# A change to a kernel

A Trainium2 kernel in raw Bass. Each change is traced through the code before it is run; then its result is given, and at the end why.

## The inputs

From the reference program:

~~~python
D_MODEL = 1024
BATCH = 1
SEQ = 1024
DEPTH = 1
DEC_BATCH = 8
DEC_SEQ = 16
PAST_LEN = 256
CHUNK = 64
N_META = 16
Q_BLOCK = 128
RWKV_HEAD_DIM = 64
RWKV_WIDTH = D_MODEL // 2
RWKV_HEADS = RWKV_WIDTH // RWKV_HEAD_DIM
DECAY_LORA = 64
AAA_LORA = 64
GATE_LORA = 128
DECAY_SCALE = 0.6065306597126334
V_HEAD = 64
MLA_WIDTH = D_MODEL - RWKV_WIDTH
MLA_HEADS = MLA_WIDTH // V_HEAD
Q_LORA = 384
KV_LORA = 256
QK_NOPE = 64
QK_ROPE = 32
ATTN_SCALE = (QK_NOPE + QK_ROPE) ** -0.5
ROPE_THETA = 10000.0
MIX_WIDTH = RWKV_WIDTH + MLA_WIDTH
C_RWKV = 3 * RWKV_WIDTH + DECAY_LORA + AAA_LORA + GATE_LORA
C_MLA = Q_LORA + KV_LORA + QK_ROPE
C_IN = C_RWKV + C_MLA
D_FF = 4 * D_MODEL
LN_EPS = 1e-5
RMS_EPS = 1e-6
GN_EPS = 64e-5
DEEPNORM_ALPHA = (2.0 * DEPTH) ** 0.25
DEEPNORM_BETA = (8.0 * DEPTH) ** -0.25
NEG_INF = -1e30
kernel_name = 'hymba_rwkv7_mla_streaming_encoder_step'
~~~

The reference program's inputs, by name, type and shape:

~~~text
x_prompt: float32 [1, 1024, 1024]
x_sample: float32 [8, 16, 1024]
cache_mla_latent: float32 [1, 8, 256, 256]
cache_mla_rope: float32 [1, 8, 256, 32]
state_rwkv: float32 [1, 8, 8, 64, 64]
state_shift: float32 [1, 8, 1, 1792]
meta_tokens: float32 [16, 1024]
ln_in_g: float32 [1024]
ln_in_b: float32 [1024]
w_in: float32 [1, 1024, 2464]
mu_shift: float32 [1, 1792]
w_decay_up: float32 [1, 64, 512]
decay_base: float32 [1, 512]
w_aaa_up: float32 [1, 64, 512]
aaa_base: float32 [1, 512]
w_gate_up: float32 [1, 128, 512]
k_k: float32 [1, 512]
k_a: float32 [1, 512]
r_k: float32 [1, 512]
gn_g: float32 [1, 512]
gn_b: float32 [1, 512]
q_norm_g: float32 [1, 384]
w_qb: float32 [1, 384, 768]
kv_norm_g: float32 [1, 256]
w_kvb: float32 [1, 256, 1024]
mla_out_g: float32 [1, 512]
w_out: float32 [1, 1024, 1024]
ln1_g: float32 [1, 1024]
ln1_b: float32 [1, 1024]
w_up: float32 [1, 1024, 4096]
w_down: float32 [1, 4096, 1024]
ln2_g: float32 [1, 1024]
ln2_b: float32 [1, 1024]
~~~

## The kernel

This version passes the check below. Parts that the changes do not touch are left out, as marked.

~~~python
from contextlib import ExitStack
import numpy as np
import concourse.bass as bass
from concourse import mybir
F32 = mybir.dt.float32
F32R = mybir.dt.float32r
I32 = mybir.dt.int32
ALU = mybir.AluOpType
ACT = mybir.ActivationFunctionType
X = mybir.AxisListType.X
P = 128
D = 1024
KD = D // P
META = 16
SEQ = 1024
DEC_B, DEC_T = 8, 16
PAST = 256
SAMPLE = DEC_B * DEC_T
PROMPT = META + SEQ
TOKENS = PROMPT + SAMPLE
HEADS, HD = 8, 64
W = HEADS * HD
PAIRS = HEADS // 2
LORA = 64
C_RWKV = 3 * W + 2 * LORA + P
Q_LORA, KV_LORA, ROPE, NOPE = 384, 256, 32, 64
C_IN = C_RWKV + Q_LORA + KV_LORA + ROPE
QH = NOPE + ROPE
D_FF = 4 * D
ALPHA = 2.0 ** 0.25
LN_EPS, RMS_EPS, GN_EPS = 1e-5, 1e-6, 64e-5
DECAY = 0.6065306597126334
SCALE = QH ** -0.5
RSQRT_SEED = 0x5F3759DF
TILES = [(0, META)] + [(META + P * i, P) for i in range(SEQ // P + 1)]
LAST = len(TILES) - 1
class Semaphores:
    def __init__(self, nc, all_, prefix):
        self.nc, self.all, self.prefix, self.known = nc, all_, prefix, {}
    def __call__(self, name):
        if name not in self.known:
            self.known[name] = self.nc.alloc_semaphore(name=self.prefix + name)
            self.all.append(self.known[name])
        return self.known[name]
class Steps:
    def __init__(self, eng, sem):
        self.eng, self.sem, self.n = eng, sem, 0
    def __call__(self, ins):
        self.n += 1
        ins.then_inc(self.sem, 1)
        self.eng.wait_ge(self.sem, self.n)
def rsqrt(dve, step, y, x, t):
    step(dve.tensor_scalar(t.bitcast(I32), x.bitcast(I32), 1, None, ALU.arith_shift_right))
    step(dve.tensor_scalar(y.bitcast(I32), t.bitcast(I32), -1.0, float(RSQRT_SEED), ALU.mult, ALU.add))
    for _ in range(3):
        step(dve.tensor_tensor(t, y, y, ALU.mult))
        step(dve.scalar_tensor_tensor(t, t, -0.5, x, ALU.mult, ALU.mult))
        step(dve.scalar_tensor_tensor(y, t, 1.5, y, ALU.add, ALU.mult))
def layer_norm_stats(dve, step, x, st, mv, rs, t, n):
    step(dve.bn_stats(st[0:n, 0:6], x[:, 0:512]))
    step(dve.bn_stats(st[0:n, 6:12], x[:, 512:1024]))
    step(dve.bn_aggr(mv[0:n, 0:2], st[0:n, 0:12]))
    step(dve.tensor_scalar(mv[0:n, 1:2], mv[0:n, 1:2], LN_EPS, None, ALU.add))
    rsqrt(dve, step, rs[0:n, 0:1], mv[0:n, 1:2], t[0:n, 0:1])
def spin(pe, out, w, moving, times):
    for _ in range(times):
        pe.matmul(out, w, moving, start=True, stop=True)
def bcast(row, n=P):
# ... lines 69 to 78 stand in the diff
    seq = []
    for w in range(NW):
        seq.append((0, w))
        if w < NW - 2:
            seq.append((1, w))
    seq += [(1, w) for w in range(NW) if (1, w) not in seq]
    return seq
FIRST = first_pair()
def turned_after(c, w):
    return (c, w) == (1, 0) if w == 0 else c == 0 and w + 1 < NW
def phase_project(nc, io, M):
    with ExitStack() as ctx:
        def sb(name, shape, dt=F32):
            return ctx.enter_context(nc.sbuf_tensor(name, shape, dt))
        S = Semaphores(nc, io["semaphores"], "a_")
        x = [M["ring"][:, i, :] for i in range(RING)]
        g_row, b_row = M["ring"][:, 4, :], M["ring"][:, 5, :]
        rows_early = [M["pr0"], M["pr"]]
# ... lines 97 to 103 stand in the diff
        out = [sb(f"a_o{i}", [P, CH]) for i in range(4)]
        zero = sb("a_zero", [N_CH, CH])
        pT = [ctx.enter_context(nc.psum_tensor(f"a_pT{i}", [P, 4, P], F32)) for i in range(4)]
        pO = [ctx.enter_context(nc.psum_tensor(f"a_pO{i}", [P, 512], F32)) for i in range(4)]
        w_in = io["w_in"][0].rearrange("(k p) n -> p k n", p=P)
        block = ctx.enter_context(nc.Block())
# ... lines 110 to 116 stand in the diff
                return io["meta_tokens"]
            if i == LAST:
                return io["x_sample"].rearrange("b t d -> (b t) d")
            return io["x_prompt"][0, P * (i - 1):P * i, :]
        @block.sync
        def _(sp):
            def load_x(w):
                if w >= RING:
                    sp.wait_ge(S("h_transposed"), 2 * (w - RING) + 2)
                    sp.wait_ge(S(f"h_stored{w % RING}"), 16 * (w // RING))
                sp.dma_start(x[w % RING][0:tokens(w)[1], :], x_rows(w)).then_inc(S(f"x_landed{w % RING}"), 16)
            def load_w(c, slot):
                sp.dma_start(w_raw[slot][:, :, :], w_in[:, :, bass.ds(c * CH, CH)]).then_inc(S(f"w_landed{slot}"), 16)
# ... lines 130 to 156 stand in the diff
                    sp.wait_ge(S("h_transposed"), 2 * NW)
                    for s in range(RING):
                        sp.wait_ge(S(f"h_stored{s}"), 16 * len(range(s, NW, RING)))
                sp.wait_ge(S("w_lo"), N_CH - 1 + i)
                sp.dma_start(rows_early[i][0:n, 0:C_RWKV], io["p"][1 + t0:1 + t0 + n, 0:C_RWKV])\
                  .then_inc(S(f"early_landed{i}"), 16)
                sp.dma_start(past_early[i][0:n, 0:C_RWKV], io["p"][t0:t0 + n, 0:C_RWKV]).then_inc(S(f"early_landed{i}"), 16)
            load_x(0)
            sp.dma_start(g_row[:, :], bcast(io["ln_in_g"])).then_inc(S("gb_landed"), 16)
            sp.dma_start(b_row[:, :], bcast(io["ln_in_b"])).then_inc(S("gb_landed"), 16)
            load_w(0, 0)
            sp.dma_start(ident[:, :], io["ident"]).then_inc(S("ident_landed"), 16)
            load_x(1)
            load_x(2)
            load_w(1, 1)
            load_x(3)
            sp.wait_ge(S("zero_set"), 1)
            sp.dma_start(io["p"][0].rearrange("(c n) -> c n", n=CH), zero[:, :]).then_inc(S("zero_stored"), 16)
# ... lines 175 to 185 stand in the diff
                pair(2 * j, True)
            pair(N_CH - 2, False)
            sp.wait_ge(S("zero_stored"), 16)
# ... lines 189 to 194 stand in the diff
            pool.memset(zero[:, :], 0.0).then_inc(S("zero_set"), 1)
            for w in range(NW):
                t0, n = tokens(w)
                pool.wait_ge(S("h_ready"), w + 1)
                pool.dma_start(io["h"][t0:t0 + n, :], x[w % RING][0:n, :]).then_inc(S(f"h_stored{w % RING}"), 16)
            for s in range(RING):
                pool.wait_ge(S(f"h_stored{s}"), 16 * len(range(s, NW, RING)))
        @block.scalar
        def _(act):
            def w_high(c, slot):
                act.wait_ge(S(f"w_landed{slot}"), (c - slot) * 8 + 16)
                act.activation(w_hi[slot][:, :, :], w_raw[slot][:, :, :], ACT.Copy).then_inc(S("w_hi"), 1)
            def h_high(w):
# ... lines 208 to 233 stand in the diff
                    w_high(2, 0)
            with act.Fori(1, N_CH // 2 - 1) as j:
                pair(2 * j, True)
            pair(N_CH - 2, False)
        @block.vector
        def _(dve):
            step = Steps(dve, S("dve_step"))
            def w_low(c, slot):
                dve.wait_ge(S("w_hi"), c + 1)
                dve.tensor_tensor(w_lo[slot][:, :, :], w_raw[slot][:, :, :], w_hi[slot][:, :, :].bitcast(F32),
                                  ALU.subtract).then_inc(S("w_lo"), 1)
            def moments(batch):
                w0, w1 = batch
                for w in range(w0, w1):
                    n, t = tokens(w)[1], w - w0
                    dve.wait_ge(S(f"x_landed{w % RING}"), 16 * (w // RING + 1))
                    step(dve.bn_stats(stats[0:n, t, 0:6], x[w % RING][0:n, 0:512]))
                    step(dve.bn_stats(stats[0:n, t, 6:12], x[w % RING][0:n, 512:1024]))
                    step(dve.bn_aggr(mean[0:n, t, 0:2], stats[0:n, t, 0:12]))
            def scales(batch):
                w0, w1 = batch
                n, m = max(tokens(w)[1] for w in range(w0, w1)), w1 - w0
                step(dve.tensor_scalar(mean[0:n, 0:m, 1], mean[0:n, 0:m, 1], LN_EPS, None, ALU.add))
                rsqrt(dve, step, rstd[0:n, 0:m], mean[0:n, 0:m, 1], tmp[0:n, 0:m])
            def norm(w, t):
                n, h = tokens(w)[1], x[w % RING]
                if w == 0:
                    dve.wait_ge(S("gb_landed"), 32)
                step(dve.scalar_tensor_tensor(h[0:n, :], h[0:n, :], mean[0:n, t, 0:1], g_row[0:n, :],
                                              ALU.subtract, ALU.mult))
                dve.scalar_tensor_tensor(h[0:n, :], h[0:n, :], rstd[0:n, t:t + 1], b_row[0:n, :], ALU.mult, ALU.add)\
# ... lines 265 to 270 stand in the diff
                    dve.tensor_tensor(at, pT[2 * (w % 2) + b][:, :, 0:n],
                                      hT[0][:, 4 * b:4 * b + 4, COLS[w]:COLS[w] + n].bitcast(F32), ALU.subtract)\
                       .then_inc(S("h_lo"), 1)
            moments(BATCHES[0])
            scales(BATCHES[0])
            norm(0, 0)
            moments(BATCHES[1])
            w_low(0, 0)
            h_low(0)
            w_low(1, 1)
            scales(BATCHES[1])
            norm(1, 0)
            for batch in BATCHES[2:]:
                w0, w1 = batch
                moments(batch)
                h_low(w0 - 1)
                scales(batch)
                norm(w0, 0)
                norm(w0 + 1, 1)
                h_low(w0)
            h_low(NW - 1)
            w_low(2, 0)
            with dve.Fori(1, N_CH // 2 - 1) as j:
                w_low(2 * j + 1, 1)
                w_low(2 * j + 2, 0)
            w_low(N_CH - 1, 1)
            dve.wait_ge(S("weights_landed"), 16 * len(mix_loads(io, M)))
            for i in range(EARLY):
                n = TILES[i][1]
                p_, past = rows_early[i][0:n, 0:C_RWKV], past_early[i][0:n, 0:C_RWKV]
                dve.wait_ge(S(f"early_landed{i}"), 32)
                step(dve.tensor_tensor(past, past, p_, ALU.subtract))
                step(dve.tensor_tensor(past, past, M["mu"][0:n, :], ALU.mult))
# ... lines 304 to 319 stand in the diff
                parts = [(hT[0], w_hi[half]), (hT[0], w_lo[half]), (hT[1], w_hi[half])]
                for a, (h, wt) in enumerate(parts):
                    for k in range(KD):
                        last = pe.matmul(pO[slot][0:n, 0:CH], h[:, k, at], wt[:, k, :],
                                         start=(a == 0 and k == 0), stop=(a == 2 and k == KD - 1))
                last.then_inc(S("p_filled"), 1)
            def pair(c, more):
                for half in range(2):
# ... lines 328 to 334 stand in the diff
            turn(0)
# ... lines 336 to 345 stand in the diff
                pair(2 * j, True)
            pair(N_CH - 2, False)
BLK = 3
N_BLK = (SEQ + SAMPLE) // (BLK * P)
N_TILE = BLK * N_BLK
NT = BLK * P
NF = D_FF // P
N_UNIT = NF * N_BLK
RAW = 4
def phase_mlp(nc, io):
    with ExitStack() as ctx:
        def sb(name, shape, dt=F32):
            return ctx.enter_context(nc.sbuf_tensor(name, shape, dt))
        S = Semaphores(nc, io["semaphores"], "c_")
        ident = sb("c_ident", [P, P])
        rows = {n: sb(f"c_{n}", [P, D]) for n in ("ln1_g", "ln1_b", "ln2_g", "ln2_b")}
        mix = [sb(f"c_mix{i}", [P, D]) for i in range(3)]
        res = [sb(f"c_res{b}", [P, BLK, D]) for b in range(N_BLK)]
        zT_hi = [sb(f"c_zT_hi{i}", [P, KD, NT], F32R) for i in range(2)]
        zT_lo = [sb(f"c_zT_lo{i}", [P, KD, NT], F32R) for i in range(2)]
        raw = [sb(f"c_raw{i}", [P, D]) for i in range(RAW)]
        wo_hi, wo_lo = sb("c_wo_hi", [P, KD, D], F32R), sb("c_wo_lo", [P, KD, D], F32R)
        relu = [sb(f"c_relu{i}", [P, NT]) for i in range(2)]
        hid = [sb(f"c_hid{i}", [P, NT]) for i in range(2)]
        hid_hi = [sb(f"c_hh{i}", [P, NT], F32R) for i in range(2)]
        hid_lo = [sb(f"c_hl{i}", [P, NT], F32R) for i in range(2)]
        stats, tmp = sb("c_st", [P, BLK, 12]), sb("c_t", [P, BLK])
        mean, rstd = sb("c_mv", [P, BLK, 2]), sb("c_rs", [P, BLK])
        pY = [ctx.enter_context(nc.psum_tensor(f"c_pY{i}", [P, 512], F32)) for i in range(2 * BLK)]
        pU = [ctx.enter_context(nc.psum_tensor(f"c_pU{i}", [P, 512], F32)) for i in range(2)]
        w_up = io["w_up"][0].rearrange("(k p) n -> p k n", p=P)
        w_out, w_down = io["w_out"][0], io["w_down"][0]
        row_raw, up_raw = raw[0:2], [raw[2 + i][:, :].rearrange("p (k n) -> p k n", k=KD) for i in range(2)]
        row_hi, row_lo = [wo_hi[:, i, :] for i in range(2)], [wo_lo[:, i, :] for i in range(2)]
        up_hi = [wo_hi[:, 2 + i, :].rearrange("p (k n) -> p k n", k=KD) for i in range(2)]
        up_lo = [wo_lo[:, 2 + i, :].rearrange("p (k n) -> p k n", k=KD) for i in range(2)]
        LAST_WO_SHARED = 3
        LATE = 4
        spare_hi, spare_lo = (z[0][:, :, :].rearrange("p k n -> p (k n)") for z in (zT_hi, zT_lo))
        row_hi, row_lo = (rows_ + [z[:, D * i:D * (i + 1)] for i in range(2)]
                          for rows_, z in ((row_hi, spare_hi), (row_lo, spare_lo)))
        hid_hi, hid_lo = ([h[:, :] for h in hid_] + [z[:, 2 * D + NT * i:2 * D + NT * (i + 1)] for i in range(2)]
                          for hid_, z in ((hid_hi, spare_hi), (hid_lo, spare_lo)))
        block = ctx.enter_context(nc.Block())
        def y_rows(T):
            if T == SEQ // P:
                return io["o_y_s"].rearrange("b t d -> (b t) d")
            return io["o_y_p"][0, P * T:P * (T + 1), :]
        def slot_of(U):
            return U % 2 if U < N_UNIT - 2 else 2 + U % 2
        def of(T):
            return res[T // BLK][:, T % BLK, :]
        def zT_at(q):
            n, t, k4 = q // 2 // BLK, q // 2 % BLK, 4 * (q % 2)
            return n % 2, slice(k4, k4 + 4), slice(P * t, P * (t + 1))
        def turned(T, h1=False):
            q = 2 * (T + (N_TILE if h1 else 0))
            return (q, q + 1)
        @block.sync
        def _(sp):
            def load_mix(T):
                if T >= 3:
                    sp.wait_ge(S("turned"), 2 * (T - 2))
                sp.dma_start(mix[T % 3][:, :], io["mix"][P * T:P * (T + 1), :]).then_inc(S(f"mix_landed{T % 3}"), 16)
            def load_out(k):
                if k >= RAW:
                    sp.wait_ge(S("wo_lo"), k - RAW + 1)
                sp.dma_start(raw[k % RAW][:, :], w_out[P * k:P * (k + 1), :]).then_inc(S(f"wo_landed{k % RAW}"), 16)
            def load_h(T):
                sp.dma_start(of(T), io["h"][META + P * T:META + P * (T + 1), :]).then_inc(S(f"h_landed{T}"), 16)
            def load_norm(n):
                sp.dma_start(rows[n][:, :], bcast(io[n])).then_inc(S(f"{n}_landed"), 16)
            def load_row(U):
                f, slot = U % NF, U % 2
                if U < 2:
                    sp.wait_ge(S("wo_lo"), KD - RAW + slot + 1)
                else:
                    sp.wait_ge(S("row_lo"), U - 1)
                sp.dma_start(row_raw[slot][:, :], w_down[P * f:P * (f + 1), :]).then_inc(S(f"row_landed{slot}"), 16)
            def load_up(U):
                f, slot = U % NF, U % 2
                if U < 2:
                    sp.wait_ge(S("wo_lo"), KD - RAW + 2 + slot + 1)
                else:
                    sp.wait_ge(S("up_lo"), U - 1)
                sp.dma_start(up_raw[slot], w_up[:, :, P * f:P * (f + 1)]).then_inc(S(f"up_landed{slot}"), 16)
# ... lines 432 to 471 left out
        def _(pool):
            scaled = [0]
            def scale(T, kind):
# ... lines 475 to 477 left out
                g = rows["ln1_g" if kind == "h1" else "ln2_g"]
                scaled[0] += 1
                pool.tensor_tensor(of(T), of(T), g[:, :], ALU.mult).then_inc(S("scaled"), 1)
            def shift(T, kind):
# ... lines 482 to 484 left out
                b = rows["ln1_b" if kind == "h1" else "ln2_b"]
# ... lines 486 to 512 left out
        def _(act):
# ... lines 514 to 522 left out
            def row_high(U):
                slot = U % 2
                act.wait_ge(S(f"row_landed{slot}"), 16 * (U // 2 + 1))
# ... lines 526 to 529 left out
                act.activation(row_hi[slot_of(U)], row_raw[slot][:, :], ACT.Copy).then_inc(S("row_hi"), 1)
            def up_high(U):
                slot = U % 2
                act.wait_ge(S(f"up_landed{slot}"), 16 * (U // 2 + 1))
# ... lines 534 to 537 left out
                act.activation(up_hi[slot], up_raw[slot], ACT.Copy).then_inc(S("up_hi"), 1)
# ... lines 539 to 580 left out
        def _(dve):
# ... lines 582 to 604 left out
            def add_residual(T, kind):
# ... lines 606 to 613 left out
                for half in range(2):
                    x = of(T)[:, 512 * half:512 * half + 512]
                    dve.scalar_tensor_tensor(x, x, ALPHA, pY[2 * (T % BLK) + half][:, :], ALU.mult, ALU.add)\
# ... lines 617 to 623 left out
            def scales(t0, t1):
                step(dve.tensor_scalar(mean[:, t0:t1, 1], mean[:, t0:t1, 1], LN_EPS, None, ALU.add))
                rsqrt(dve, step, rstd[:, t0:t1], mean[:, t0:t1, 1], tmp[:, t0:t1])
# ... lines 627 to 685 left out
            def finish(T):
                t, x = T % BLK, of(T)
                step(dve.scalar_tensor_tensor(x, x, mean[:, t, 0:1], rows["ln2_g"][:, :], ALU.subtract, ALU.mult))
                dve.scalar_tensor_tensor(x, x, rstd[:, t:t + 1], rows["ln2_b"][:, :], ALU.mult, ALU.add)\
# ... lines 690 to 704 left out
        def _(pe):
# ... lines 706 to 721 left out
            def add_rows(t, lhs, hi, lo, first=False, final=False, banks_free=None):
                for half in range(2):
                    if banks_free:
                        pe.wait_ge(S(banks_free[0]), banks_free[1] + half + 1)
                    for a, (x, w) in enumerate([(lhs[0], hi), (lhs[0], lo), (lhs[1], hi)]):
                        last = pe.matmul(pY[2 * t + half][:, :], x, w[:, 512 * half:512 * half + 512],
                                         start=first and a == 0, stop=final and a == 2, skip_group_check=True)
                return last
            def out_rows(T, k, banks_free=None):
                z, t = T // BLK % 2, T % BLK
                lhs = (zT_hi[z][:, k, P * t:P * (t + 1)], zT_lo[z][:, k, P * t:P * (t + 1)])
                last = add_rows(t, lhs, wo_hi[:, k, :], wo_lo[:, k, :], first=k == 0, final=k == KD - 1,
                                banks_free=banks_free)
                if k == KD - 1:
# ... lines 736 to 738 left out
            def out_tile(T):
                pe.wait_ge(S("zT_lo"), 2 * T + 2)
                for k in range(KD):
                    out_rows(T, k, banks_free=("h1_summed", 2 * (T - BLK)) if k == 0 else None)
                    if k == KD // 2 - 1:
# ... lines 744 to 749 left out
            def up(b, U, slot):
# ... lines 751 to 753 left out
                for a, (w, x) in enumerate(parts):
                    for k in range(KD):
                        last = pe.matmul(pU[slot][:, 0:NT], w[slot][:, k, :], x[:, k, :],
                                         start=(a == 0 and k == 0), stop=(a == 2 and k == KD - 1))
                last.then_inc(S("up_done"), 1)
            def down_part(t, slot, first=False, final=False, banks_free=None):
                lhs = (hid_hi[slot][:, P * t:P * (t + 1)], hid_lo[slot][:, P * t:P * (t + 1)])
                last = add_rows(t, lhs, row_hi[slot], row_lo[slot], first, final, banks_free)
# ... lines 762 to 767 left out
            def down(U, slot):
                down_wait(U)
                for t in range(BLK):
                    last = down_part(t, slot)
# ... lines 772 to 778 left out
            for k in range(KD - 2):
# ... lines 780 to 783 left out
            pe.wait_ge(S("wo_lo"), KD)
            for T in range(BLK):
                for k in (KD - 2, KD - 1):
# ... lines 787 to 844 left out
LEVELS = {META: 3, P: 5}
# ... lines 846 to 848 left out
def heads(ap, width=HD):
    return ap.rearrange("p (h d) -> p h d", d=width)
class Jobs:
    def __init__(self, S, banks, tag):
        self.S, self.banks, self.tag, self.number = S, banks, tag, {}
# ... lines 854 to 874 left out
def mix_weights(sb):
# ... lines 876 to 888 left out
    for r, width in ROWS_EARLY:
        M[r] = sb(f"m_{r}", [P, width])
# ... lines 891 to 914 left out
def schedule(vector=False, scalar=False):
# ... lines 916 to 960 left out
    return [(s, i, v) for s, i, v in steps if i >= EARLY or s not in ("shift_diff", "shift")]
def phase_mix_prompt(nc, io, M):
    with ExitStack() as ctx:
        def sb(name, shape, dt=F32):
            return ctx.enter_context(nc.sbuf_tensor(name, shape, dt))
        def psum(name, shape):
            return ctx.enter_context(nc.psum_tensor(name, shape, F32))
        S = Semaphores(nc, io["semaphores"], "b_")
# ... lines 969 to 995 left out
        vall, vmeta, vbd = sb("b_v", [P, SEQ // P, W]), mixed[0:META, 0:W], sb("b_vbd", [P, W])
# ... lines 997 to 1000 left out
        sm, pm = sb("b_sm", [P, HEADS, META]), sb("b_pm", [P, HEADS, META])
# ... lines 1002 to 1011 left out
        NP = len(TILES) - 1
# ... lines 1013 to 1024 left out
        def four(bank, n, rows=None):
            return bank[0:(n if rows is None else rows), 0:4 * n].rearrange("p (k n) -> p k n", k=4)
        def chunk_no(i, c_):
            return 0 if i == 0 else 2 * i - 1 + c_
        def wait_shifted(eng, i):
            if i >= EARLY:
                eng.wait_ge(S("shifted"), i + 1 - EARLY)
        def wait_rows(eng, i):
            if i >= EARLY:
                eng.wait_ge(S(f"pr_landed{i % 2}"), 16 * (i // 2))
        def key_jobs(i):
            return [list(range(j, min(j + 4, i + 1))) for j in range(1, i + 1, 4)]
        @block.tensor
        def _(pe):
# ... lines 1039 to 1073 left out
            for step, i, v in schedule():
                t0, n = TILES[i]
# ... lines 1076 to 1168 left out
                if step == "through":
# ... lines 1170 to 1177 left out
                    for out, lhs in ((Z, CM), (Y, QM)) if i else ((Z, CM),):
                        for h in range(HEADS):
                            for ck in chunks:
                                C = rows_of(n, ck)
                                pe.matmul(out[C, h % 2, h // 2, :], lhs[C, h, 0:min(n, CHUNK)], V[C, HD * h:HD * h + HD],
                                          start=lhs is CM and h < 2, stop=False, skip_group_check=True)
# ... lines 1184 to 1205 left out
                if step == "scan_sa":
                    bank_sa, bank = J.fill(pe, (i, "SA", v)), J.fill(pe, (i, "S", v))
                    for h in range(HEADS):
                        cols = slice(HD * h, HD * h + HD)
                        out = bank[HD * (h % 2):HD * (h % 2) + HD, HD * (h // 2):HD * (h // 2) + HD]
                        pe.matmul(out, kt[R, cols], p_[R, 2 * W + HD * h:2 * W + HD * h + HD],
# ... lines 1212 to 1219 left out
                if step == "scan_s":
                    J.wait_taken(pe, (i, "SA", v))
                    bank = J.banks[J.number[(i, "S", v)] % len(J.banks)]
                    for h in range(HEADS):
                        cols = slice(HD * h, HD * h + HD)
                        out = bank[HD * (h % 2):HD * (h % 2) + HD, HD * (h // 2):HD * (h // 2) + HD]
                        last = pe.matmul(out, a[R, cols], SA[R, cols], start=False, stop=True, skip_group_check=True)
# ... lines 1227 to 1233 left out
                if step == "score":
                    if v == 0:
# ... lines 1236 to 1240 left out
                        for h in range(HEADS):
                            last = pe.matmul(bank[0:n, META * h:META * h + META], qT[0:QH, h, 0:n], kTall[0:QH, h, 0:META],
# ... lines 1243 to 1253 left out
                    for k0 in range(0, P * i, 512):
                        k1 = min(k0 + 512, P * i)
                        last = pe.matmul(SC[:, k0:k1], qT[:, v, :], kTall[:, v, META + k0:META + k1],
# ... lines 1257 to 1292 left out
        def _(sp):
            def load(i):
                t0, n = TILES[i]
                if i >= EARLY:
                    sp.wait_ge(S("state_ready"), chunk_no(i - 1, 0) + 1)
                    sp.wait_ge(S("bonus_ready"), i - 1)
                    sp.dma_start(pr[i % 2][0:n, :], io["p"][1 + t0:1 + t0 + n, :]).then_inc(S(f"pr_landed{i % 2}"), 16)
# ... lines 1300 to 1308 left out
                if i >= EARLY:
                    sp.dma_start(prev[0:n, 0:C_RWKV], io["p"][t0:t0 + n, 0:C_RWKV] if i < NP else io["prev"])\
                      .then_inc(S("prev_landed"), 16)
                sp.dma_start(table[0:n, :], io["table"][t0:t0 + n, :]).then_inc(S("table_landed"), 16)
            def store_mix(i):
                t0, n = TILES[i]
                sp.wait_ge(S("rw_out"), i)
                sp.wait_ge(S("at_out"), i)
                sp.dma_start(io["mix"][t0 - META:t0 - META + n, :], mixed[:, :]).then_inc(S("mix_stored"), 16)
            load(0)
            sp.dma_start(M["q_norm_g"][:, :], bcast(io["q_norm_g"][0])).then_inc(S("q_norm_landed"), 16)
            rows = io["p"][1 + PROMPT:1 + TOKENS, 0:C_RWKV].rearrange("(b t) c -> b t c", b=DEC_B)
            before = io["prev"].rearrange("(b t) c -> b t c", b=DEC_B)
            shifts = [(before[:, 1:DEC_T, :], rows[:, 0:DEC_T - 1, :]), (before[:, 0, :], io["state_shift"][0, :, 0, :]),
                      (io["o_shift_s"][0, :, 0, :], rows[:, DEC_T - 1, :]),
                      (io["o_shift_p"][0, 0], io["p"][PROMPT:PROMPT + 1, 0:C_RWKV])]
            for i in range(NP):
                t0, n = TILES[i]
                sp.wait_ge(S("c_ready"), i + 1)
                sp.dma_start(io["o_lat_p"][0, 0, t0:t0 + n, :], c[0:n, :]).then_inc(S("c_stored"), 16)
                sp.wait_ge(S("kr_ready"), i + 1)
                sp.dma_start(io["o_rope_p"][0, 0, t0:t0 + n, :], kr[0:n, :]).then_inc(S("kr_stored"), 16)
                load(i + 1)
                if i == 0:
                    sp.wait_ge(S("vbd_zero"), 1)
                    J.wait_taken(sp, (0, "v"))
                    for h in range(HEADS):
                        sp.dma_start(vbd[META * h:META * h + META, HD * h:HD * h + HD], vmeta[:, HD * h:HD * h + HD])\
# ... lines 1337 to 1353 left out
        def _(pool):
            step = Steps(pool, S("pool_step"))
            for s, i, v in schedule():
                t0, n = TILES[i]
# ... lines 1358 to 1360 left out
                if s == "shift_diff":
                    pool.wait_ge(S("sh_diff"), i + 1 - EARLY)
                    pool.tensor_tensor(prev[0:n, 0:C_RWKV], prev[0:n, 0:C_RWKV], M["mu"][0:n, :], ALU.mult).then_inc(S("sh_mu"), 1)
                if s == "turn" and i:
                    pool.wait_ge(S("q_ready"), i)
                    if i >= 2:
                        pool.wait_ge(S("scored"), HEADS * (i - 1))
                        past = kTall[QH:QH + 1, :, t0 + CHUNK - P:t0]
                        pool.memset(past, 0.0).then_inc(S("past_set"), 1)
                        pool.wait_ge(S("past_set"), i - 1)
                    pool.memset(kTall[QH:QH + 1, :, t0 + CHUNK:t0 + P], 1.0).then_inc(S("later_set"), 1)
# ... lines 1372 to 1424 left out
        def _(act):
            for s, i, v in schedule(scalar=True):
                t0, n = TILES[i]
                p_ = pr[i % 2]
                a, kt, gate, bonus, wl = a_[i % 2], kt_[i % 2], gate_[i % 2], bonus_[i % 2], wl_[i % 2]
                if s == "squares":
# ... lines 1431 to 1434 left out
                    for m, (c0, width) in enumerate(((C_RWKV, Q_LORA), (C_RWKV + Q_LORA, KV_LORA))):
                        act.activation(tmp[0:n, 0:width], p_[0:n, c0:c0 + width], ACT.Square,
                                       accum_out=ssq[0:n, m:m + 1]).then_inc(S("ssq_ready"), 1)
                        act.wait_ge(S("ssq_ready"), 2 * i + m + 1)
                if s == "turn_latent":
# ... lines 1440 to 1443 left out
                    J.taken(act.activation(kTall[NOPE:QH, :, t0:t0 + n], src, ACT.Copy), (i, "cT"))
# ... lines 1445 to 1473 left out
                if s == "decay":
# ... lines 1475 to 1487 left out
                    to, m = (wl, 2) if i < NP else (M["wl"], DEC_B)
                    J.taken(act.activation(to[:, :, :], bank[:, 0:PAIRS * m].rearrange("p (g c) -> p g c", g=PAIRS), ACT.Exp,
# ... lines 1490 to 1566 left out
        def _(dve):
            step = Steps(dve, S("dve_step"))
            dve.memset(laT[LORA:LORA + 1, :, :], 1.0).then_inc(S("ones_set"), 1)
            for s, i, v in schedule(vector=True):
                t0, n = TILES[i]
# ... lines 1572 to 1574 left out
                if s == "shift_diff":
                    wait_rows(dve, i)
                    dve.wait_ge(S("prev_landed"), 16 * (i + 1 - EARLY))
                    dve.tensor_tensor(prev[0:n, 0:C_RWKV], prev[0:n, 0:C_RWKV], p_[0:n, 0:C_RWKV], ALU.subtract)\
                       .then_inc(S("sh_diff"), 1)
                if s == "shift":
                    dve.wait_ge(S("sh_mu"), i + 1 - EARLY)
                    dve.tensor_tensor(p_[0:n, 0:C_RWKV], p_[0:n, 0:C_RWKV], prev[0:n, 0:C_RWKV], ALU.add)\
                       .then_inc(S("shifted"), 1)
                    dve.wait_ge(S("shifted"), i + 1 - EARLY)
# ... lines 1585 to 1637 left out
                if s == "latent_keys":
                    bank = J.take(dve, (i, "kn"))
                    for g in range(2):
                        src = bank[NOPE * g:NOPE * g + NOPE, 0:4 * n].rearrange("p (k n) -> p k n", k=PAIRS)
                        last = dve.tensor_copy(kTall[0:NOPE, g:HEADS:2, t0:t0 + n], src)
# ... lines 1643 to 1656 left out
                if s in ("grams", "grams_q"):
                    for name, dst, mask in ((("XC", XC, up_c), ("A", IA, low_c)) if s == "grams" else (("QP", QP, eq_c),)):
                        for g in range(2):
# ... lines 1660 to 1664 left out
                            if name == "A":
                                src, to = heads(bank[0:n, 0:256])[:, :, 0:m], dst[0:n, g:HEADS:2, 0:m]
                                over = mask.bitcast(I32)[0:n, 0:m].unsqueeze(1).to_broadcast([n, PAIRS, m])
                            else:
                                src = bank[0:n, :].rearrange("p (x k d) -> p x k d", x=2, k=PAIRS)[:, :, :, 0:m]
                                to = dst[0:n, :, g:HEADS:2, 0:m]
                                over = mask.bitcast(I32)[0:n, 0:m].unsqueeze(1).unsqueeze(1).to_broadcast([n, 2, PAIRS, m])
                            last = dve.copy_predicated(to, over, src)
# ... lines 1673 to 1777 left out
def phase_mix_sample(nc, io, M):
    with ExitStack() as ctx:
        def sb(name, shape, dt=F32):
            return ctx.enter_context(nc.sbuf_tensor(name, shape, dt))
        def psum(name, shape):
            return ctx.enter_context(nc.psum_tensor(name, shape, F32))
        S = Semaphores(nc, io["semaphores"], "s_")
# ... lines 1785 to 1831 left out
        t0 = PROMPT
# ... lines 1833 to 1843 left out
        def four(bank, rows=P):
            return bank[0:rows, 0:4 * P].rearrange("p (k n) -> p k n", k=4)
# ... lines 1846 to 1849 left out
        def _(pe):
            def turns(name, pieces, rows=P):
                bank = J.fill(pe, name)
                for out, src in pieces(bank):
                    last = pe.transpose(out, src, ident[0:rows, 0:rows])
                J.filled(last)
            for step, v in sample_steps("tensor"):
# ... lines 1857 to 2011 left out
                if step == "context":
# ... lines 2013 to 2016 left out
                    for k in range(2):
                        out, cols = bank[:, P * k:P * k + P], slice(P * k, P * k + P)
                        for m in range(2):
                            pe.matmul(out, lat[:, m, v, cols], PTb[v % 2][:, m, :], start=m == 0, stop=False)
                        last = pe.matmul(out, lat_new[:, v, cols], PTb[v % 2][0:T, 2, :], start=False, stop=True)
# ... lines 2022 to 2033 left out
        def _(sp):
# ... lines 2035 to 2049 left out
            sp.dma_start(io["o_lat_s"][0].rearrange("b t l -> (b t) l"), c[:, :]).then_inc(S("stored"), 16)
            sp.dma_start(io["o_rope_s"][0].rearrange("b t r -> (b t) r"), kr[:, :]).then_inc(S("stored"), 16)
# ... lines 2052 to 2054 left out
            for b in range(B):
                sp.wait_ge(S("state_new"), b // 2 + 1)
                sp.dma_start(io["o_state_s"][b].rearrange("(g p) v -> p g v", p=P), state[:, :, b, :])\
                  .then_inc(S("stored"), 16)
            sp.wait_ge(S("rw_out"), 1)
            sp.wait_ge(S("at_out"), 1)
            sp.dma_start(io["mix"][SEQ:SEQ + P, :], mixed[:, :]).then_inc(S("stored"), 16)
            sp.wait_ge(S("stored"), 16 * (3 + B))
# ... lines 2063 to 2161 left out
        def _(dve):
            step = Steps(dve, S("dve_step"))
            for s, v in sample_steps("vector"):
# ... lines 2165 to 2198 left out
                if s == "gram_x":
                    for g in range(2):
                        bank = J.take(dve, ("XC", g))
                        half = lambda m: m[:, g:HEADS:2, :]
                        dve.copy_predicated(half(IA), sides(low_s.bitcast(I32), PAIRS), squares(bank, 0, PAIRS))
                        dve.copy_predicated(half(X0), sides(up_s.bitcast(I32), PAIRS), squares(bank, 1, PAIRS))
                        J.taken(dve.tensor_tensor(half(CM), squares(bank, 2, PAIRS), sides(up_s, PAIRS), ALU.mult), ("XC", g))
                if s == "gram_q":
                    for g in range(2):
                        bank = J.take(dve, ("QP", g))
                        half = lambda m: m[:, g:HEADS:2, :]
                        dve.tensor_tensor(half(QM), squares(bank, 0, PAIRS), sides(eq_s, PAIRS), ALU.mult)
                        J.taken(dve.tensor_tensor(half(PT), squares(bank, 1, PAIRS), sides(eq_s, PAIRS), ALU.mult), ("QP", g))
# ... lines 2212 to 2263 left out
def constants():
# ... lines 2265 to 2285 left out
    cvec[:, 3], cvec[:, 4] = HALF * CHUNK, HALF * META
# ... lines 2287 to 2305 left out
SCRATCH = {"h": (TOKENS, D), "p": (TOKENS + 1, C_IN), "prev": (SAMPLE, C_RWKV), "mix": (SEQ + SAMPLE, D)}
def build(nc, io):
# ... lines 2308 to 2312 left out
    with ExitStack() as ctx:
        def sb(name, shape, dt=F32):
            return ctx.enter_context(nc.sbuf_tensor(name, shape, dt))
# ... lines 2316 to 2337 left out
    io = {n: nc.dram_tensor(n, a.shape, F32, kind="ExternalInput").ap() for n, a in arrays.items()}
# ... lines 2339 to 2345 left out
~~~

## The check

Each version is built for the chip and then run in the instruction-level simulator with its race detector on. The run must end, and the outputs must be finite and agree with the reference within bounds. A version can fail by a data race, a semaphore race, a deadlock, NaN or inf, wrong values, a read of memory that it has not written, or a refusal by the build. The simulator fills memory that was never written with NaN and refuses most reads of bytes that still belong to an earlier tile.

## Change 1, to the kernel above

~~~diff
--- before.py
+++ after.py
@@ -69,10 +69,14 @@
     return row.rearrange("(a n) -> a n", a=1).broadcast_to([n, row.shape[-1]])
 CH = C_IN // 8
 N_CH = C_IN // CH
+STRIP = 32
+N_STRIP = P // STRIP
+CS = CH // N_STRIP
 EARLY = 2
-ORDER = list(range(1, LAST + 1)) + [0]
+META_W = 2
+ORDER = list(range(1, META_W + 1)) + [0] + list(range(META_W + 1, LAST + 1))
 NW = len(ORDER)
-COLS = [P * w for w in range(NW)]
+COLS = [P * (w - (w > META_W)) for w in range(NW)]
 BATCHES = [(0, 1), (1, 2)] + [(w, w + 2) for w in range(2, NW, 2)]
 RING = 4
 def first_pair():
@@ -97,7 +101,8 @@
         past_early = [M["ring"][:, 2 * i:2 * i + 2, :].rearrange("p a d -> p (a d)") for i in range(EARLY)]
         ident = sb("a_ident", [P, P])
         stats, mean, rstd, tmp = sb("a_st", [P, 2, 12]), sb("a_mv", [P, 2, 2]), sb("a_rs", [P, 2]), sb("a_t", [P, 2])
-        hT = [sb("a_hT_hi", [P, KD, TOKENS], F32R), sb("a_hT_lo", [P, KD, TOKENS], F32R)]
+        hT = [sb("a_hT_hi", [P, KD, TOKENS - META], F32R), sb("a_hT_lo", [P, KD, TOKENS - META], F32R)]
+        hT_meta = sb("a_hT_meta", [P, KD, META])
         w_raw = [rows_early[i][:, :].rearrange("p (k n) -> p k n", k=KD) for i in range(2)]
         w_hi = [sb(f"a_wh{i}", [P, KD, CH], F32R) for i in range(2)]
         w_lo = [sb(f"a_wl{i}", [P, KD, CH], F32R) for i in range(2)]
@@ -110,7 +115,8 @@
         def tokens(w):
             return TILES[ORDER[w]]
         def tiles_of(half, more):
-            return list(range(NW)) if more or half == 0 else [NW - 1] + list(range(NW - 1))
+            whole = list(range(NW))
+            return whole if more or half == 0 else [META_W] + whole[0:META_W] + whole[META_W + 1:]
         def x_rows(w):
             i = ORDER[w]
             if i == 0:
@@ -130,27 +136,35 @@
             def store_p(done, c, slot, w):
                 t0, n = tokens(w)
                 sp.wait_ge(S("p_drained"), done + 1)
+                if w == META_W:
+                    for g in range(N_STRIP):
+                        cols = bass.ds(c * CH + CS * g, CS)
+                        sem = S(f"p_stored{slot}") if g == 0 else S("strips_stored")
+                        sp.dma_start(io["p"][1 + t0:1 + t0 + n, cols], out[slot][STRIP * g:STRIP * g + n, 0:CS])\
+                          .then_inc(sem, 16)
+                    return
                 sp.dma_start(io["p"][1 + t0:1 + t0 + n, bass.ds(c * CH, CH)], out[slot][0:n, :])\
                   .then_inc(S(f"p_stored{slot}"), 16)
             def pair(c, more):
                 for half in range(2):
-                    if more:
-                        sp.wait_ge(S("w_lo"), c + half + 1)
-                        load_w(c + half + 2, half)
                     for m, w in enumerate(tiles_of(half, more)):
-                        if not more and (half, m) in ((0, 0), (1, EARLY)):
+                        if not more and (half, m) in ((0, META_W + 1), (1, EARLY + 1)):
                             for slot in range(4):
-                                sp.wait_ge(S(f"p_stored{slot}"), 16 * ((c + half) * NW + m) // 4)
-                        if not more and (half, m) == (0, 0):
+                                sp.wait_ge(S(f"p_stored{slot}"), 16 * ((c + half) * NW + EARLY * half) // 4)
+                            sp.wait_ge(S("strips_stored"), 16 * (N_STRIP - 1) * (c + 2 * half))
+                        if not more and (half, m) == (0, META_W + 1):
                             load_shifted(0)
-                        if not more and (half, m) == (0, 6):
+                        if not more and (half, m) == (1, 1):
                             load_shifted(1)
-                        if not more and (half, m) == (1, EARLY):
+                        if not more and (half, m) == (1, EARLY + 1):
                             for i in range(EARLY):
                                 t0, n = TILES[i]
                                 sp.dma_start(rows_early[i][0:n, C_RWKV:C_IN], io["p"][1 + t0:1 + t0 + n, C_RWKV:C_IN])\
                                   .then_inc(S("rest_landed"), 16)
                         store_p((c + half) * NW + m, c + half, (NW * half + m) % 4, w)
+                        if more and w == META_W:
+                            sp.wait_ge(S("w_lo"), c + half + 1)
+                            load_w(c + half + 2, half)
             def load_shifted(i):
                 t0, n = TILES[i]
                 if i == 0:
@@ -175,11 +189,10 @@
             for s, (c, w) in enumerate(FIRST):
                 if c == 0 and w + RING < NW:
                     load_x(w + RING)
-                if s in (4, 6):
-                    h = (s - 4) // 2
-                    sp.wait_ge(S("w_lo"), h + 1)
-                    load_w(2 + h, h)
                 store_p(s, c, s % 4, w)
+                if w == META_W:
+                    sp.wait_ge(S("w_lo"), c + 1)
+                    load_w(2 + c, c)
             for dst, src in mix_loads(io, M):
                 sp.dma_start(dst, src).then_inc(S("weights_landed"), 16)
             with sp.Fori(1, N_CH // 2 - 1) as j:
@@ -189,6 +202,7 @@
             sp.wait_ge(S("weights_landed"), 16 * len(mix_loads(io, M)))
             for slot in range(4):
                 sp.wait_ge(S(f"p_stored{slot}"), 16 * (NW * N_CH // 4))
+            sp.wait_ge(S("strips_stored"), 16 * (N_STRIP - 1) * N_CH)
             sp.wait_ge(S("rest_landed"), 16 * EARLY)
         @block.gpsimd
         def _(pool):
@@ -208,26 +222,34 @@
                 n = tokens(w)[1]
                 for b in range(2):
                     act.wait_ge(S("h_transposed"), 2 * w + b + 1)
-                    act.activation(hT[0][:, 4 * b:4 * b + 4, COLS[w]:COLS[w] + n], pT[2 * (w % 2) + b][:, :, 0:n],
+                    to = hT_meta[:, 4 * b:4 * b + 4, :] if w == META_W else hT[0][:, 4 * b:4 * b + 4, COLS[w]:COLS[w] + n]
+                    act.activation(to, pT[2 * (w % 2) + b][:, :, 0:n],
                                    ACT.Copy).then_inc(S("h_hi"), 1)
-            def drain(done, slot, w, stored):
+            def drain(done, slot, w, stored, strips=None):
                 n = tokens(w)[1]
                 act.wait_ge(S("p_filled"), done + 1)
                 if stored is not None:
                     act.wait_ge(S(f"p_stored{slot}"), stored)
-                act.activation(out[slot][0:n, :], pO[slot][0:n, 0:CH], ACT.Copy).then_inc(S("p_drained"), 1)
+                if strips is not None:
+                    act.wait_ge(S("strips_stored"), 16 * (N_STRIP - 1) * strips)
+                width = CS if w == META_W else CH
+                rows = P if w == META_W else n
+                act.activation(out[slot][0:rows, 0:width], pO[slot][0:rows, 0:width], ACT.Copy).then_inc(S("p_drained"), 1)
             def pair(c, more):
                 for half in range(2):
                     for m, w in enumerate(tiles_of(half, more)):
                         u = NW * half + m
-                        drain((c + half) * NW + m, u % 4, w, c * 4 * NW + 16 * (u // 4))
+                        after_meta = m >= 4 and tiles_of(half, more)[m - 4] == META_W
+                        drain((c + half) * NW + m, u % 4, w, c * 4 * NW + 16 * (u // 4),
+                              c + half + 1 if after_meta else None)
                         if m == 1 and (half == 0 or more):
                             w_high(c + half + 1, 1 - half)
             w_high(0, 0)
             h_high(0)
             w_high(1, 1)
             for s, (c, w) in enumerate(FIRST):
-                drain(s, s % 4, w, 16 * (s // 4) if s >= 4 else None)
+                drain(s, s % 4, w, 16 * (s // 4) if s >= 4 else None,
+                      FIRST[s - 4][0] + 1 if s >= 4 and FIRST[s - 4][1] == META_W else None)
                 if turned_after(c, w):
                     h_high(w + 1)
                 if (c, w) == (0, NW - 1):
@@ -265,6 +287,8 @@
                    .then_inc(S("h_ready"), 1)
             def h_low(w):
                 n = tokens(w)[1]
+                if w == META_W:
+                    return
                 for b in range(2):
                     dve.wait_ge(S("h_hi"), 2 * w + b + 1)
                     at = hT[1][:, 4 * b:4 * b + 4, COLS[w]:COLS[w] + n]
@@ -304,16 +328,28 @@
                 step(dve.tensor_tensor(p_, p_, past, ALU.add))
         @block.tensor
         def _(pe):
+            def wait_split(w, b):
+                if w == META_W:
+                    pe.wait_ge(S("h_hi"), 2 * w + b + 1)
+                else:
+                    pe.wait_ge(S("h_lo"), 2 * (w - (w > META_W)) + b + 1)
             def turn(w):
                 n = tokens(w)[1]
                 pe.wait_ge(S("h_ready"), w + 1)
                 for b in range(2):
                     if w >= 2:
-                        pe.wait_ge(S("h_lo"), 2 * (w - 2) + b + 1)
+                        wait_split(w - 2, b)
                     for k in range(4):
                         last = pe.transpose(pT[2 * (w % 2) + b][:, k, 0:n],
                                             x[w % RING][0:n, P * (4 * b + k):P * (4 * b + k + 1)], ident[0:n, 0:n])
                     last.then_inc(S("h_transposed"), 1)
+            def project_meta(slot, c, half):
+                pe.wait_ge(S(f"w_landed{half}"), (c - half) * 8 + 16)
+                for k in range(KD):
+                    for g in range(N_STRIP):
+                        last = pe.matmul(pO[slot][STRIP * g:STRIP * g + META, 0:CS], hT_meta[:, k, :],
+                                         w_raw[half][:, k, CS * g:CS * (g + 1)], start=k == 0, stop=k == KD - 1)
+                last.then_inc(S("p_filled"), 1)
             def project(slot, half, w):
                 n = tokens(w)[1]
                 at = slice(COLS[w], COLS[w] + n)
@@ -328,7 +364,10 @@
                     pe.wait_ge(S("w_lo"), c + half + 1)
                     for m, w in enumerate(tiles_of(half, more)):
                         pe.wait_ge(S("p_drained"), (c + half) * NW + m - 3)
-                        project((NW * half + m) % 4, half, w)
+                        if w == META_W:
+                            project_meta((NW * half + m) % 4, c + half, half)
+                        else:
+                            project((NW * half + m) % 4, half, w)
             pe.wait_ge(S("ident_landed"), 16)
             pe.wait_ge(S("x_landed0"), 16)
             spin(pe, pO[3][:, 0:P], ident[:, :], ident[:, :], 11)
@@ -336,10 +375,13 @@
             for s, (c, w) in enumerate(FIRST):
                 if w == 0:
                     pe.wait_ge(S("w_lo"), c + 1)
-                pe.wait_ge(S("h_lo"), 2 * w + 2)
+                wait_split(w, 1)
                 if s >= 4:
                     pe.wait_ge(S("p_drained"), s - 3)
-                project(s % 4, c, w)
+                if w == META_W:
+                    project_meta(s % 4, c, c)
+                else:
+                    project(s % 4, c, w)
                 if turned_after(c, w):
                     turn(w + 1)
             with pe.Fori(1, N_CH // 2 - 1) as j:
~~~

### Trace

1. Hunks in order.
 - Constants: adds `STRIP=32`, `N_STRIP=4`, `CS=CH//4`, `META_W=2`; `ORDER` and `COLS` change.
 - Buffers: `hT` loses 16 columns; F32 `hT_meta` is added.
 - `tiles_of`: the last half runs the meta tile first.
 - `store_p`: the meta tile goes out as four DMAs, `g==0` on `p_stored{slot}` and the rest on the new `strips_stored`.
 - SP `pair` and FIRST loop: `load_w` moves behind the meta store; `load_shifted` moves; a final strips wait is added.
 - ScalarE: `h_high` writes `hT_meta`; `drain` takes `strips` and a width.
 - VectorE: `h_low` returns for the meta tile.
 - PE: `wait_split`, `project_meta`, and the calls to them.

2. Sizes. C_IN = 1792 + 672 = 2464, so CH = 308 and CS = 77, with 4·77 = 308 exact. `TILES` has 10 entries and LAST = 9, so ORDER = [1,2,0,3..9] and NW = 10. COLS gives w=0→0, w=1→128, w=3→256, up to w=9→1024, ending at 1152 = TOKENS − META. Space shrinks: two buffers lose 8·16·4 = 512 bytes each, and `hT_meta` adds 512.

3. Does the batch (2,4) read unwritten statistics, since w=2 has 16 rows but `scales` uses n = 128? `mean[:, 0, :]` rows 16–127 were written by batches (0,1) and (1,2) with full tiles. Stale but finite; `norm(2,0)` then uses rows 0–15 only. Closed.

4. Counts of `h_lo`. w=0 gives 2, w=1 gives 4, w=2 none, w=3 gives 6. `wait_split(3,1)` asks 2·(3−1)+2 = 6, which agrees. For `turn(4)`, `wait_split(2,b)` asks `h_hi` ≥ 5+b; ScalarE is the only reader of `pT[b]` for the meta tile, so the reuse is ordered. The read of `hT_meta` in `project_meta` follows `wait_split(w, 1)`, that is `h_hi` ≥ 6. Both halves written.

5. `project_meta` operands. `hT_meta[:, k, :]` is [128,16] F32, and `w_raw[half][:, k, CS*g:...]` is [128,77] F32. Outputs start at partitions 0, 32, 64, 96, which are the column-tile starts the Trainium skill's TensorE page allows. The four accumulations are interleaved in one bank, each with `start=k == 0`. The PSUM page gives the zero region as the bank times the quadrants written; each strip of 16 rows lies in its own quadrant, so one start does not clear another's bits. Closed.

6. `drain` reads `pO[slot][0:P, 0:77]`, while rows 16–31 of each quadrant are not written by the meta matmuls. Are they unwritten? FIRST runs (0,0),(1,0),(0,1),(1,1),(0,2),(1,2),..., so the first meta units are s=4 in slot 0 and s=5 in slot 1. Units 0 and 1 filled those banks on all 128 rows and 308 columns. The bytes are old but finite, and the stores take only 16 rows per strip. No NaN comes from this.

7. `w_raw` lifetime. PE now reads `w_raw` in `project_meta`. `load_w(2,0)` follows `store_p(4,...)`, which waits `p_drained` ≥ 5, hence `p_filled` ≥ 5, plus `w_lo` ≥ 1. PE, ScalarE and VectorE are all finished with the slot. The middle pair c=2: `load_w(4,0)` comes after the meta store at m=2; ScalarE's `w_high(4,0)` comes at half 1, m=1, so the load has been issued before. No cycle. PE's own wait `w_landed{half}` ≥ (c−half)·8+16 gives 16 for c=0, 16 for c=1, 32 for c=2 and 3, matching one DMA per chunk. `load_shifted(0)` at (0,3) and `load_shifted(1)` at (1,1) both follow the meta store of their slot.

8. Now `strips_stored`. Each meta store adds three DMAs of 16, so 48 per chunk. In FIRST, s=4 is the meta tile of c=0 and s=5 that of c=1, one directly behind the other. SP does: `store_p(4)`, wait `w_lo` ≥ 1, `load_w(2,0)`, then `store_p(5)` after `p_drained` ≥ 6. Nothing there waits for the strips of unit 4.

 ScalarE drains 4, 5, 6, 7, then 8. For s=8, `FIRST[4]` is (0,2), so `strips` = 1 and the wait is `strips_stored` ≥ 48. The other wait is `p_stored0` ≥ 32, which covers unit 0 and strip g=0 of unit 4 only.

 Does drain 8 come before unit 5's strips can increment? Drain 5 precedes drain 8 on ScalarE, so SP may already have issued unit 5's three strips. Up to 96 increments can be under way when the wait asks for 48. Three DMAs of unit 5, or a mixture, can supply the 48 while a strip of unit 4 is still reading `out[0]`.

9. Does queue order save it? All six DMAs are issued by SP. The DMA page says completion is not FIFO per issuing engine, and that two DMAs in flight on one semaphore can let a wait for the earlier one pass early; it asks for one semaphore per in-flight slot. So the wait for 48 does not identify unit 4's strips. When it passes early, drain 8 overwrites `out[0]` columns 0–307 under a strip's read. The fault stands: different increments can meet one wait.

10. Other uses of the same semaphore. Drain 9 waits for 96, the total issued so far; exact. In a later pair, the meta units are 10 apart, and drain m=6 waits 48·(c+half+1) before the next meta unit is drained, so one set is in flight. The last half has meta at m=0 (u=10) with its wait at m=4; unit u=2's wait sits at u=6, earlier. SP's (0,3) wait is 48·6 = 288 with c=6's strips possibly counted, but ScalarE waited for the first 288 before c=6's meta drain, which SP has waited on. (1,3) waits 48·8, the total. Only the FIRST pair is exposed.

11. Remaining counts. `p_stored` waits: (0,3) asks 16·60/4 = 240 and (1,3) asks 16·72/4 = 288, covering tiles META_W and 0 of the last half. Each slot's stores are serialised by `drain`. These agree.

12. Weighing. Arithmetic, operands, lifetimes and counts hold elsewhere. The `strips_stored` ≥ 48 wait in drain 8, with unit 5's strips able to be in flight, is a structural ambiguity in the order graph, so a detector should report it whether or not timing makes the data wrong. The forecast is a semaphore race, with an overwrite race on `out[0]` as its consequence.

Verdict before the run: it fails with a semaphore race (chance of passing: 12 in 100).

### Result

The version failed with a semaphore race.

~~~text
SemaphoreRace: Activation (I-527) waits for semaphore $119 a_strips_stored >= 48, which can be met by SP (I-82) (incremented it to 16), SP (I-83) (incremented it to 32), SP (I-84) (incremented it to 48) and also by SP (I-89) (incremented it to 64), SP (I-90) (incremented it to 80), SP (I-91) (incremented it to 96): on hardware the wait may pass after either.
~~~

## Trying a fix

Step 8 already finds it. I-527 is ScalarE's drain 8 wait for 48; I-82 to I-84 are likely unit 4's strips, I-89 to I-91 unit 5's, all on `a_strips_stored`. Even and odd chunks get separate counts, because only neighbouring chunks' strips can overlap.

~~~diff
--- before.py
+++ after.py
@@ -134,5 +134,5 @@
             def load_w(c, slot):
                 sp.dma_start(w_raw[slot][:, :, :], w_in[:, :, bass.ds(c * CH, CH)]).then_inc(S(f"w_landed{slot}"), 16)
-            def store_p(done, c, slot, w):
+            def store_p(done, c, slot, w, side):
                 t0, n = tokens(w)
                 sp.wait_ge(S("p_drained"), done + 1)
@@ -140,5 +140,5 @@
                     for g in range(N_STRIP):
                         cols = bass.ds(c * CH + CS * g, CS)
-                        sem = S(f"p_stored{slot}") if g == 0 else S("strips_stored")
+                        sem = S(f"p_stored{slot}") if g == 0 else S(f"strips_stored{side}")
                         sp.dma_start(io["p"][1 + t0:1 + t0 + n, cols], out[slot][STRIP * g:STRIP * g + n, 0:CS])\
                           .then_inc(sem, 16)
@@ -152,5 +152,6 @@
                             for slot in range(4):
                                 sp.wait_ge(S(f"p_stored{slot}"), 16 * ((c + half) * NW + EARLY * half) // 4)
-                            sp.wait_ge(S("strips_stored"), 16 * (N_STRIP - 1) * (c + 2 * half))
+                            for side in range(2):
+                                sp.wait_ge(S(f"strips_stored{side}"), 8 * (N_STRIP - 1) * (c + 2 * half))
                         if not more and (half, m) == (0, META_W + 1):
                             load_shifted(0)
@@ -162,5 +163,5 @@
                                 sp.dma_start(rows_early[i][0:n, C_RWKV:C_IN], io["p"][1 + t0:1 + t0 + n, C_RWKV:C_IN])\
                                   .then_inc(S("rest_landed"), 16)
-                        store_p((c + half) * NW + m, c + half, (NW * half + m) % 4, w)
+                        store_p((c + half) * NW + m, c + half, (NW * half + m) % 4, w, half)
                         if more and w == META_W:
                             sp.wait_ge(S("w_lo"), c + half + 1)
@@ -190,5 +191,5 @@
                 if c == 0 and w + RING < NW:
                     load_x(w + RING)
-                store_p(s, c, s % 4, w)
+                store_p(s, c, s % 4, w, c)
                 if w == META_W:
                     sp.wait_ge(S("w_lo"), c + 1)
@@ -203,5 +204,6 @@
             for slot in range(4):
                 sp.wait_ge(S(f"p_stored{slot}"), 16 * (NW * N_CH // 4))
-            sp.wait_ge(S("strips_stored"), 16 * (N_STRIP - 1) * N_CH)
+            for side in range(2):
+                sp.wait_ge(S(f"strips_stored{side}"), 8 * (N_STRIP - 1) * N_CH)
             sp.wait_ge(S("rest_landed"), 16 * EARLY)
         @block.gpsimd
@@ -232,5 +234,6 @@
                     act.wait_ge(S(f"p_stored{slot}"), stored)
                 if strips is not None:
-                    act.wait_ge(S("strips_stored"), 16 * (N_STRIP - 1) * strips)
+                    side, base = strips
+                    act.wait_ge(S(f"strips_stored{side}"), 8 * (N_STRIP - 1) * (base + 2))
                 width = CS if w == META_W else CH
                 rows = P if w == META_W else n
@@ -242,5 +245,5 @@
                         after_meta = m >= 4 and tiles_of(half, more)[m - 4] == META_W
                         drain((c + half) * NW + m, u % 4, w, c * 4 * NW + 16 * (u // 4),
-                              c + half + 1 if after_meta else None)
+                              (half, c) if after_meta else None)
                         if m == 1 and (half == 0 or more):
                             w_high(c + half + 1, 1 - half)
@@ -250,5 +253,5 @@
             for s, (c, w) in enumerate(FIRST):
                 drain(s, s % 4, w, 16 * (s // 4) if s >= 4 else None,
-                      FIRST[s - 4][0] + 1 if s >= 4 and FIRST[s - 4][1] == META_W else None)
+                      (FIRST[s - 4][0], 0) if s >= 4 and FIRST[s - 4][1] == META_W else None)
                 if turned_after(c, w):
                     h_high(w + 1)
~~~

Drains 8 and 9 now each wait for 48 on their own semaphore. Pair c asks 24·(c+2), SP asks 144 and then 192 on both, and the end asks 192. Chunk 6's strips follow ScalarE's wait for 144, so SP's later wait stays safe. The risks are one more semaphore and a fault hidden behind the first, such as the interleaved strip groups or the moved early loads; the recounted orders make passing likely. Chance of passing: 82 in 100.

The patched version passed the check.

The run confirms that the message is gone; the patched version was not run on a chip. The patch cures the fault, keeps both chunks' strips in flight together, and costs one more semaphore. Of the neighbouring chunks only 0 and 1 do overlap, since every later meta drain follows a strips wait. The hunks in `pair` pass the new arguments of `store_p` and `drain` and recount each side; by step 10 the later pairs had no ambiguous wait of their own. The printed lines show no other place to mend.

## Why change 1 failed

The message rests on this rule: a wait for at least a count is unsafe when an increment that it did not count is ordered neither after the wait nor after the increments that it counted, and can help to meet the wait in their place. Drain 8 waits for the 48 of unit 4's strips, and the increments of unit 5's strips are ordered after neither. The kernel before the change had no `strips_stored`; its meta tile came last in `ORDER` and left in one DMA on `p_stored{slot}`, which `drain` serialises for each slot.

The trace in hindsight. Steps 8 and 9 decided it, and both hold. Step 10's finding that the later pairs are ordered fits the pass. In the simulator the patched version raises no complaint about the interleaved strips in one bank, the stale PSUM rows in the wide drain or the moved early loads. Step 12's overwrite of `out[0]` is not shown by a run.

To carry over. When a store is split into several DMAs on one new shared semaphore, list every group that can have been issued before each wait passes. Either the wait asks for the running total, or any group that it does not count is ordered after the wait or after the counted increments, or each in-flight slot needs its own semaphore.
